# A change to a kernel

A Trainium2 kernel in Tile. Each change is traced through the code before it is run; then its result is given, and at the end why.

## The inputs

From the reference program:

~~~python
D_MODEL = 1024
BATCH = 1
SEQ = 256
DEPTH = 4
N_MIXERS = 3
N_A = (DEPTH + 2) // 3
N_B = (DEPTH + 1) // 3
N_C = DEPTH // 3
EPS = 1e-6
GM_CHUNK = 128
GM_GROUPS = 8
GM_INNER = 2 * D_MODEL
GM_GROUP_DIM = GM_INNER // GM_GROUPS
MLA_HEADS = 8
MLA_Q_RANK = D_MODEL // 4
MLA_KV_RANK = D_MODEL // 8
MLA_NOPE = 128
MLA_ROPE = 64
MLA_V = 128
ROPE_THETA = 10000.0
ATTN_BLOCK = 128
HG_HEADS = 8
HG_DK = 128
HG_DV = D_MODEL // HG_HEADS
HG_CHUNK = 64
FF_DIM = 2816
CONV_W = 3
kernel_name = 'hybrid_gmlp_mla_hgrn2_convffn_adaln'
~~~

The reference program's inputs, by name, type and shape:

~~~text
x: float32 [1, 256, 1024]
c: float32 [1, 1024]
positions: int32 [1, 256]
ada_w: float32 [4, 1024, 6144]
ada_b: float32 [4, 6144]
mix_norm_g: float32 [4, 1024]
ffn_norm_g: float32 [4, 1024]
gm_w_in: float32 [2, 1024, 4096]
gm_ln_g: float32 [2, 2048]
gm_ln_b: float32 [2, 2048]
gm_w_s: float32 [2, 8, 128, 128]
gm_b_s: float32 [2, 8, 128]
gm_w_out: float32 [2, 2048, 1024]
mla_w_a: float32 [1, 1024, 448]
mla_q_norm_g: float32 [1, 256]
mla_kv_norm_g: float32 [1, 128]
mla_w_qb: float32 [1, 256, 1536]
mla_w_kvb: float32 [1, 128, 2048]
mla_w_o: float32 [1, 1024, 1024]
hg_lb: float32 [4, 1024]
hg_w_in: float32 [1, 1024, 4096]
hg_norm_g: float32 [1, 128]
hg_w_o: float32 [1, 1024, 1024]
ff_w_up: float32 [4, 1024, 5632]
ff_conv_w: float32 [4, 3, 5632]
ff_conv_b: float32 [4, 5632]
ff_w_down: float32 [4, 2816, 1024]
final_g: float32 [1024]
~~~

## The kernel

This version passes the check below. Parts that the changes do not touch are left out, as marked.

~~~python
import contextlib
import math
from contextlib import ExitStack
import numpy as np
import concourse.bass as bass
from concourse import mybir
F32 = mybir.dt.float32
F32R = mybir.dt.float32r
I32 = mybir.dt.int32
U8 = mybir.dt.uint8
AF = mybir.ActivationFunctionType
ALU = mybir.AluOpType
AX = mybir.AxisListType
PSUM = bass.MemoryType.PSUM
D = 1024
S = 256
L = 4
P = 128
KC = D // P
EPS = 1e-6
NF = 22
GI = 2048
NRAW = 5
GAPS = [3, 0, 5, 4, 7, 3, 4, 0]
GAPW = 7
GAPBIG = 4
LAST = 2
GCH = 6
KOUT = 1
VVAT = (1, 1)
ESACT = 1
OUTS = ((0, 0, 4), (0, 4, 4), (1, 0, 4), (1, 4, 4))
CONVAT = (3,)
SQACT = [3, 7]
WARM = 12
FIRST = "a0 d v0 a1 a2 d v1 a3 v2 a4 d v3 a5 v4 a6 d v5 a7 v6 p v7"
DMA_AHEAD = 1
LAG = 2
OLAG = 1
ROPE = 1
MLA_ADA = 6
HGF = 2
HGO = "o0 o1 s0 a0 o2 s1 a1 n0 o3 s2 n1 w0 s3 n2 w1 n3 w2 w3"
ENDLAG = 1
STLAG = 3
ADA_P = [(0, 5), (1, 2), (1, 3), (2, 4), (2, 5), (3, 1), (3, 3), (3, 4), (3, 5)]
ADA_D = [(0, 2), (0, 3), (0, 4), (1, 0), (1, 1), (1, 4), (1, 5), (2, 0), (2, 1), (2, 2), (2, 3), (3, 0), (3, 2)]
RATE = {("mix", 0): (0.05, 0.4), ("u", 0): (0.1, 0.9), ("go", 0): (0.35, 0.7), ("up", 0): (0.05, 0.05),
        ("dn", 0): (0.0, 0.8), ("mix", 1): (1.85, 0.6), ("up", 1): (0.05, 0.2), ("dn", 1): (0.0, 0.85),
        ("mix", 2): (0.05, 0.4), ("lev", 2): (0.9, 0.25), ("hout", 2): (0.25, 1.05), ("up", 2): (0.0, 0.15),
        ("dn", 2): (0.1, 1.0), ("mix", 3): (0.1, 1.6), ("u", 3): (0.05, 1.5), ("go", 3): (0.2, 1.25),
        ("up", 3): (0.35, 0.0), ("dn", 3): (0.0, 0.7)}
MAGIC = 12582912.0
TWO_PI = 2.0 * math.pi
_COLS = {}
_n = 0
for _name, _w in (("mix_g", 32), ("ada_b", 192), ("ffn_g", 32), ("final_g", 8), ("qg", 2), ("kvg", 1),
                  ("gmlb", 32), ("lb", 32), ("hgn", 1)):
    _COLS[_name] = _n
    _n += _w
NPRM = _n
def col(name, i=0):
    return _COLS[name] + i
def consts():
    c = {}
    sel = np.zeros((P, 4), np.float32)
    sel[np.arange(4) * 32, np.arange(4)] = 1.0
    c["sel"] = sel
    c["ident"] = np.eye(P, dtype=np.float32)
    p = np.arange(P) % 32
    t = np.arange(32)
    m = np.zeros((P, 6, 32), np.int32)
    m[:, 0] = p[:, None] == t[None, :]
    for i, s in enumerate((1, 2, 4, 8, 16)):
        same = (p[:, None] // (2 * s)) == (t[None, :] // (2 * s))
        m[:, 1 + i] = same & ((p[:, None] // s) % 2 == 0) & ((t[None, :] // s) % 2 == 1)
    c["gmask"] = m
    inv = (10000.0 ** (-np.arange(0, 64, 2) / 64.0)).astype(np.float32)
    r = np.arange(P)
    c["freq"] = np.stack([inv[r % 32], np.where(r % 64 < 32, -1.0, 1.0).astype(np.float32)], 1).astype(np.float32)
    return c
def build(ctx, tc, A, out, stages=None):
# ... lines 83 to 86 left out
    one = ctx.enter_context(tc.tile_pool(name="one", bufs=1))
    wp = ctx.enter_context(tc.tile_pool(name="wp", bufs=1))
    tp = ctx.enter_context(tc.tile_pool(name="tp", bufs=1))
    pp = ctx.enter_context(tc.tile_pool(name="pp", bufs=1, space=PSUM))
    def big(name, shape=(P, 2048), dt=F32):
        return tp.tile(list(shape), dt, tag="big", name=name, bufs=10)
    def t1(name, w=256, dt=F32):
        return tp.tile([P, w], dt, tag="t1", name=name, bufs=6)
    def t2(name, shape=(P, 512), dt=F32):
        return tp.tile(list(shape), dt, tag="t2", name=name, bufs=3)
    def sm(name, w, dt=F32):
        return tp.tile([P, w], dt, tag="sm", name=name, bufs=6)
    def acc(name, shape=(P, 512)):
        return pp.tile(list(shape), F32, tag="acc", name=name, bufs=4)
    def misc(name, shape=(P, 512)):
        return pp.tile(list(shape), F32, tag="misc", name=name, bufs=3)
    x = one.tile([P, KC, S], F32, name="x")
    prm = one.tile([P, NPRM], F32, name="prm")
    for i in range(2):
        nc.sync.dma_start(x[:, 4 * i : 4 * i + 4, :], A["x"][:, 4 * i : 4 * i + 4, :])
    cin = one.tile([P, 8], F32, name="cin")
    nc.scalar.dma_start(cin[:], A["c"])
    n0, n1 = _COLS["ada_b"] + 48, _COLS["lb"]
    nc.scalar.dma_start(prm[:, :n0], A["prm"][:, :n0])
    sel = one.tile([P, 4], F32, name="sel")
    nc.scalar.dma_start(sel[:], A["sel"])
    ident = one.tile([P, P], F32, name="ident")
    gmask = one.tile([P, 6, 32], U8, name="gmask")
    freq = one.tile([P, 2], F32, name="freq")
    def late_consts():
        with tc.issue_after(state["lastdma"]):
            nc.sync.dma_start(prm[:, n1:], A["prm"][:, n1:])
            nc.sync.dma_start(ident[:], A["ident"])
            nc.sync.dma_start(freq[:], A["freq"])
            gm32 = t1("gm32", 192, I32)
            nc.sync.dma_start(gm32[:], A["gmask"].rearrange("p a b -> p (a b)"))
        dve.tensor_copy(gmask[:], gm32[:].rearrange("p (a b) -> p a b", a=6))
    onesw = one.tile([P, P], F32, name="ones")
    pool.memset(onesw[:], 1.0)
    ones = onesw[:, 0:32]
    epsc = one.tile([P, 1], F32, name="epsc")
    pool.memset(epsc[:], EPS)
    cact = one.tile([P, 8], F32, name="cact")
    act.activation(cact[:], cin[:], AF.Silu)
    def crep(kc):
        return cact[:, kc : kc + 1].broadcast_to([P, 32])
    plan = []
    def want(aps):
        plan.extend(aps)
    state = {"dma": 0, "conv": 0, "use": 0, "ahead": 2, "chain": (), "left": 99, "tag": "raw", "p": 0.0, "d": 0.0, "gap": 0, "rate": {"p": 0.0, "d": 0.0}}
    raws = []
    ready = []
    halves = []
    def dma_next():
        ap, n = plan[state["dma"]]
        raw = wp.tile([P, 2048], F32, tag="raw", name=f"raw{state['dma']}", bufs=NRAW)
        state["dma"] += 1
        if state["dma"] == 1:
            nc.sync.dma_start(raw[:, :1024], ap[:, :1024])
            raw_, ap = raw[:, 1024:], ap[:, 1024:]
        else:
            raw_ = raw[:, :n]
        i = nc.sync.dma_start(raw_, ap)
        state["lastdma"] = getattr(i, "ins", i)
        raws.append((raw, n))
    def conv_half():
        if not halves:
            if state["dma"] == state["conv"]:
                if state["dma"] == len(plan):
                    return
                dma_next()
            raw, n = raws.pop(0)
            ready.append([])
            halves.extend((raw, o, min(1024, n - o), state["conv"]) for o in range(0, n, 1024))
            state["conv"] += 1
        raw, o, w, n = halves.pop(0)
        wh = wp.tile([P, 1024], F32R, tag="wh", name=f"wh{n}_{o}", bufs=5)
        wl = wp.tile([P, 1024], F32R, tag="wl", name=f"wl{n}_{o}", bufs=5)
        with contextlib.ExitStack() as es:
            for ins in state["chain"]:
                es.enter_context(tc.issue_after(ins))
            act.copy(wh[:, :w], raw[:, o : o + w])
            i = dve.tensor_tensor(wl[:, :w], raw[:, o : o + w], wh[:, :w].bitcast(F32), op=ALU.subtract)
            state["sub"] = getattr(i, "ins", i)
        ready[-1].append((wh, wl))
    def unit(ahead=None, more=DMA_AHEAD):
        u = state["use"]
        ahead = state["ahead"] if ahead is None else ahead
        while state["dma"] < min(len(plan), u + ahead + (more if u else 0)):
            dma_next()
        while state["conv"] < min(len(plan), u + ahead) or halves:
            conv_half()
        state["use"] += 1
        r = ready.pop(0)
        pacing()
        return r
    def pace(kind, l, left=None, tag=None):
        state["rate"] = dict(zip("pd", RATE[kind, l]))
        state["gap"] = GAPS[2 * l + (kind in ("up", "dn"))]
        if left is not None:
            state["left"] = left
        if tag is not None:
            state["tag"] = tag
    def hl(parts, o, n):
        i, r = divmod(o, 1024)
        return parts[i][0][:, r : r + n], parts[i][1][:, r : r + n]
    def mm3(ps, lh, ll, rh, rl, start, stop):
        pe.matmul(ps, lh, rh, start=start, stop=False)
        pe.matmul(ps, lh, rl, start=False, stop=False)
        i = pe.matmul(ps, ll, rh, start=False, stop=stop)
        state["mm"] = getattr(i, "ins", i)
        return i
    mod = one.tile([P, L, 48], F32, name="mod")
    amul = one.tile([P, L, 2, 8], F32, name="amul")
    gate = one.tile([P, L, 2, 8], F32, name="gate")
    def mod_post(l, b0, n):
        part, c = divmod(b0, 8)
        m = mod[:, l, b0 : b0 + n]
        if part in (1, 4):
            name = "mix_g" if part == 1 else "ffn_g"
            g = prm[:, col(name, l * 8 + c) : col(name, l * 8 + c) + n]
            dve.scalar_tensor_tensor(amul[:, l, part // 4, c : c + n], m, 1.0, g, op0=ALU.add, op1=ALU.mult)
        elif part in (2, 5):
            dve.tensor_scalar_add(gate[:, l, part // 5, c : c + n], m, 1.0)
    def mod_store(l, b0, n, ps):
        tr = t1("adat", 32 * n)
        dve.transpose(tr[:], ps)
        c0 = col("ada_b", l * 48 + b0)
        dve.tensor_tensor(mod[:, l, b0 : b0 + n], tr[:].rearrange("p (b i) -> p b i", i=32)[:, :, 0], prm[:, c0 : c0 + n], op=ALU.add)
        mod_post(l, b0, n)
    late = []
    pend = [None, None]
    adaps = pp.tile([P, 2, 256], F32, tag="ada", name="adaps", bufs=1)
    def ada_tile(name, shape):
        if state["tag"] == "big":
            return big(name, shape)
        return wp.tile(list(shape), F32, tag="raw", name=name, bufs=NRAW)
    def ada_tensor(l, u):
        def load(i):
            raw = ada_tile(f"adaw{l}_{u}_{i}", (P, 2, 4, 256))
            nc.sync.dma_start(raw[:].rearrange("p a b c -> p (a b c)"), A["adap"][ADA_P.index((l, u)), i])
            def run():
                h = ADA_P.index((l, u)) % 2
                ps = adaps[:, h, :]
                if i == 0 and pend[h] in late:
                    late.remove(pend[h])
                    pend[h][1]()
                for k in range(2):
                    kc = 2 * i + k
                    for j in range(4):
                        pe.matmul(ps[32 * j : 32 * j + 32, :], crep(kc), raw[:, k, j, :], start=kc == 0, stop=kc == KC - 1,
                                  tile_position=(0, 32 * j))
                if i == 3:
                    pend[h] = (state["use"], lambda: mod_store(l, 8 * u, 8, ps), (l, u))
                    late.append(pend[h])
            return run
        return [lambda i=i: load(i) for i in range(4)]
    def ada_vector(l, u):
        cur_ = {}
        def load(g, half):
            raw = ada_tile(f"adaw{l}_{u}_{g}{half}", (P, 4, 512))
            nc.sync.dma_start(raw[:].rearrange("p a b -> p (a b)"), A["adad"][ADA_D.index((l, u)), g, half])
            def run():
                if half == 0:
                    cur_[g] = tp.tile([P, 512], F32, tag="aacc", name=f"aacc{l}_{u}{g}", bufs=1)
                t = cur_[g]
                for k in range(4):
                    kc = 4 * half + k
                    if kc == 0:
                        dve.tensor_scalar_mul(t[:], raw[:, k, :], cact[:, kc : kc + 1])
                    else:
                        dve.scalar_tensor_tensor(t[:], raw[:, k, :], cact[:, kc : kc + 1], t[:], op0=ALU.mult, op1=ALU.add)
                def end():
                    ps = misc(f"adv{l}_{u}{g}", (P, P))
                    with tc.issue_after(state["mm"]):
                        for j in range(4):
                            pe.matmul(ps[32 * j : 32 * j + 32, :], ones, t[:, P * j : P * j + P], start=True, stop=True,
                                      tile_position=(0, 32 * j))
                    mod_store(l, 8 * u + 4 * g, 4, ps[:])
                if half == 1:
                    late.append((state["use"] + ENDLAG, end, (l, u)))
            return run
        return [lambda g=g, h=h: load(g, h) for g in range(2) for h in range(2)]
    firsts = {}
    def ada_first(l, c):
        raw = wp.tile([P, KC, 4, 64], F32, tag="raw", name=f"adaf{c}", bufs=NRAW)
        nc.sync.dma_start(raw[:].rearrange("p a b c -> p (a b c)"), A["ada0"][l, c])
        ps = misc(f"adaf{c}", (P, 64))
        with contextlib.ExitStack() as es:
            if "pe" in firsts:
                es.enter_context(tc.issue_after(firsts["pe"]))
            for kc in range(KC):
                for j in range(4):
                    i = pe.matmul(ps[32 * j : 32 * j + 32, :], crep(kc), raw[:, kc, j, :], start=kc == 0, stop=kc == KC - 1,
                                  tile_position=(0, 32 * j))
            firsts["pe"] = getattr(i, "ins", i)
        firsts[c] = ps
    def first_store(l, c):
        tr = t1(f"adaft{c}", 64)
        dve.transpose(tr[:], firsts[c][:])
        for e in range(2):
            b = 8 * e + c
            dve.tensor_tensor(mod[:, l, b : b + 1], tr[:, 32 * e : 32 * e + 1], prm[:, col("ada_b", l * 48 + b) : col("ada_b", l * 48 + b) + 1],
                              op=ALU.add)
        mod_post(l, 8 + c, 1)
    todo = {"p": [], "d": []}
    loaded = {"p": [], "d": []}
    owner = {"p": [], "d": []}
    def ada_load(m):
        if todo[m]:
            loaded[m].append((state["use"], todo[m].pop(0)(), state["tag"] == "big"))
    def ada_run(m):
        if not loaded[m]:
            ada_load(m)
        if loaded[m]:
            loaded[m].pop(0)[1]()
            owner[m].pop(0)
    def flush(upto=None, mid=0):
        for e in list(late):
            if e[0] - mid < state["use"] if upto is None else e[2] <= upto:
                late.remove(e)
                e[1]()
    def need(l, u):
        for m in "pd":
            while owner[m] and min(owner[m]) <= (l, u):
                ada_run(m)
        flush((l, u))
    def pacing():
# ... lines 315 to 317 left out
        for m in "pd":
            while loaded[m] and loaded[m][0][0] + 2 <= state["use"] and not (m == "p" and left <= GAPW):
                ada_run(m)
        for m in "pd":
# ... lines 322 to 326 left out
        if left <= GAPW and len(loaded["p"]) < state["gap"]:
            tag, state["tag"] = state["tag"], "big" if sum(e[2] for e in loaded["p"]) < GAPBIG else "raw"
            ada_load("p")
            state["tag"] = tag
    def stat_add(ps, sq, first, last):
        for j in range(4):
            pe.matmul(ps[32 * j : 32 * j + 32, :64], ones, sq[:, 64 * j : 64 * j + 64], start=first, stop=last,
                      tile_position=(0, 32 * j))
    def stat_new(name):
        return misc(name, (P, 64))
    def rms_bc(ps, n, name, pieces=1):
        sd = sm(f"sd{name}", 64)
        i0 = act.activation(sd[:], ps[:], AF.Sqrt, bias=epsc[:], scale=1.0 / n)
        rs = sm(f"rs{name}", 64)
        i1 = dve.reciprocal(rs[:], sd[:])
        state["chain"] = (getattr(i0, "ins", i0), getattr(i1, "ins", i1))
        bc = [misc(f"bc{name}", (P, S // pieces)) for i in range(pieces)]
        for j in range(4):
            i, o = divmod(64 * j, S // pieces)
            pe.matmul(bc[i][:, o : o + 64], sel[:, j : j + 1].broadcast_to([P, P]), rs[:], start=True, stop=True)
        return bc[0] if pieces == 1 else bc
    cur = {"sq": []}
    def square_chunk(c):
# ... lines 350 to 356 left out
        if c == 0:
            act.activation(sm("warm", 1)[:], sq[:, 0:1], AF.Sqrt)
        cur["sq"].append((sq, c))
        while len(cur["sq"]) > (STLAG if c < KC - 1 else 0):
            sq, i = cur["sq"].pop(0)
            stat_add(cur["st"], sq, i == 0, i == KC - 1)
    hh = one.tile([P, KC, S], F32R, name="hh")
    hlo = one.tile([P, KC, S], F32R, name="hlo")
    def modulate_chunk(l, which, c, bc):
        b = 24 * which + c
        sh = mod[:, l, b : b + 1]
        t = t1("nt")
        dve.scalar_tensor_tensor(t[:], x[:, c, :], amul[:, l, which, c : c + 1], bc, op0=ALU.mult, op1=ALU.mult)
        act.activation(hh[:, c, :], t[:], AF.Identity, bias=sh)
        dve.scalar_tensor_tensor(hlo[:, c, :], t[:], sh, hh[:, c, :].bitcast(F32), op0=ALU.add, op1=ALU.subtract)
    def modulated(l, which):
        bc = rms_bc(cur["st"], D, f"n{l}{which}")
        while loaded["p"]:
            ada_run("p")
        need(l, 1 + 3 * which)
        for c in range(KC):
            modulate_chunk(l, which, c, bc[:])
            if c in CONVAT:
                conv_half()
    def residual(l, which, c, ps):
        need(l, 2 + 3 * which)
        dve.scalar_tensor_tensor(x[:, c, :], ps, gate[:, l, which, c : c + 1], x[:, c, :], op0=ALU.mult, op1=ALU.add)
        square_chunk(c)
    def split(h, lo, src):
        act.copy(h, src)
        dve.tensor_tensor(lo, src, h.bitcast(F32), op=ALU.subtract)
    def pair(name, apart):
        if apart:
            return [acc(f"{name}a", (P, S))[:], misc(f"{name}b", (P, S))[:]]
        t = acc(name, (P, 2, S))
        return [t[:, 0, :], t[:, 1, :]]
    def hilo(name, n):
        t = [[], []]
        for i in range((n + 7) // 8):
            for e in range(2):
                t[e].append(big(f"{name}{'hl'[e]}{i}", (P, 8, S), F32R))
        def view(e):
            def at_(c, w=1):
                v = t[e][c // 8]
                return v[:, c % 8, :] if w == 1 else v[:, c % 8 : c % 8 + w, :]
            return at_
        return view(0), view(1)
    def proj_pair(src_h, src_l, nk, name, outer=False):
        w = unit()
        ps = acc(name, (P, 2, S))
# ... lines 407 to 419 left out
    def proj_tok(blocks, name, sink, b0=0):
        for b in range(b0, blocks):
            ps = [acc(f"{name}{b}{t}") for t in range(2)]
            for half in range(2):
                w = unit()
                for k in range(4):
                    kc = half * 4 + k
                    a, bl = hl(w, k * 512, 512)
                    for t in range(2):
                        mm3(ps[t][:], hh[:, kc, t * P : t * P + P], hlo[:, kc, t * P : t * P + P], a, bl, kc == 0, kc == KC - 1)
                    if k == 1:
                        flush(mid=1)
            for t in range(2):
                sink(b, t, ps[t])
    def proj_tok_first(name, sink, start=None):
        ps = [acc(f"{name}{i}") for i in range(4)]
        def chunk(kc):
            if kc % 2 == 0:
                firsts["w"] = unit(1, 0) if start else unit(2)
            with contextlib.ExitStack() as es:
                if start and kc < KC - 1:
                    es.enter_context(tc.issue_after(firsts["pe"]))
                for b in range(2):
                    a, bl = hl(firsts["w"], (kc % 2) * 1024 + b * 512, 512)
                    for t in range(2):
                        mm3(ps[2 * b + t][:], hh[:, kc, t * P : t * P + P], hlo[:, kc, t * P : t * P + P], a, bl, kc == 0, kc == KC - 1)
            firsts["pe"] = state["mm"]
        if start:
            start(chunk)
        else:
            for kc in range(KC):
                chunk(kc)
        for i in range(4):
            sink(i // 2, i % 2, ps[i])
    hk = lambda k: hh[:, k, :]
    lk = lambda k: hlo[:, k, :]
    def gmlp_units(j):
        want([(A["gmv"][j, i], 2048) for i in range(8)])
        want([(A["gmu"][j, i], 2048) for i in range(8)])
        want([(A["gmo"][j, i], 2048) for i in range(8)])
    def gmlp(l, j, start=None):
        v = [big(f"v{t}") for t in range(2)]
        sums = sm("vsum", 8)
        def sink(b, t, ps):
            i = act.activation(v[t][:, 512 * b : 512 * b + 512], ps[:], AF.Gelu_apprx_tanh, accum_out=sums[:, 4 * t + b : 4 * t + b + 1])
            state["gelu"] = getattr(i, "ins", i)
# ... lines 466 to 471 left out
        def squares(q):
            for t in range(2):
                jk = t2("jk")
                act.activation(jk[:], v[t][:, 512 * q : 512 * q + 512], AF.Square, bias=nsh[:, t : t + 1],
                               accum_out=ss[:, 4 * t + q : 4 * t + q + 1])
        dve.tensor_reduce(nsh[:], sums[:].rearrange("p (t q) -> p t q", t=2)[:, :, 0:3], axis=AX.X, op=ALU.add)
        dve.tensor_scalar_mul(nsh[:], nsh[:], -4.0 / (3 * GI))
        for q in range(3):
# ... lines 480 to 494 left out
        for h in range(2):
            ps = misc("rsum")
            pe.matmul(ps[:], onesw[:], wr[:, 0, 4 * h : 4 * h + 4, :].rearrange("p g t -> p (g t)"), start=True, stop=True)
            act.copy(rsum[:, 4 * h : 4 * h + 4, :].rearrange("p g t -> p (g t)"), ps[:])
        wsp = big("wsp", (P, 2, 8, P))
# ... lines 500 to 502 left out
        rs = sm("vrs", 2)
        dve.tensor_reduce(mu[:], sums[:].rearrange("p (t q) -> p t q", t=2), axis=AX.X, op=ALU.add)
        dve.tensor_scalar_mul(nmu[:], mu[:], -1.0 / GI)
        with tc.issue_after(state["gelu"]):
            warm = act.activation(sm("warm", 1)[:], epsc[:], AF.Sqrt)
        squares(3)
        dve.tensor_tensor(mu[:], nmu[:], nsh[:], op=ALU.subtract)
        dve.tensor_tensor(mu[:], mu[:], mu[:], op=ALU.mult)
        dve.tensor_reduce(var[:], ss[:].rearrange("p (t q) -> p t q", t=2), axis=AX.X, op=ALU.add)
        dve.scalar_tensor_tensor(var[:], var[:], 1.0 / GI, mu[:], op0=ALU.mult, op1=ALU.subtract)
        root = act.activation(rs[:], var[:], AF.Sqrt, bias=epsc[:])
# ... lines 514 to 517 left out
        for q in range(4):
            sl = slice(512 * q, 512 * q + 512)
            for t in range(2):
                dve.scalar_tensor_tensor(v[t][:, sl], v[t][:, sl], nmu[:, t : t + 1], Gb[:, sl], op0=ALU.add, op1=ALU.mult)
        yh, yl = hilo("y", 16)
        pace("u", l)
        for i in range(8):
# ... lines 525 to 527 left out
            u = t2("u", (P, 2, S))
            with tc.issue_after(getattr(root, "ins", root)):
                act.activation(u[:], ps[:], AF.Gelu_apprx_tanh)
            g = i
# ... lines 532 to 583 left out
    def mla_units():
        want([(A["mla_a"][0], 2048), (A["mla_a"][1], 2048)])
        want([(A["mla_qb"][i], 2048) for i in range(2)])
        want([(A["mla_kvb"], 2048)])
        want([(A["mla_o"][i], 2048) for i in range(4)])
# ... lines 589 to 620 left out
        def rope(dst, a, b):
            ta, tb = t1("ra"), t1("rb")
            dve.tensor_tensor(ta[:], a, cs, op=ALU.mult)
            dve.tensor_tensor(tb[:], b, sn, op=ALU.mult)
            dve.tensor_tensor(dst, ta[:], tb[:], op=ALU.add)
# ... lines 626 to 634 left out
        for half in range(2):
# ... lines 636 to 653 left out
        def values(b, w=w):
            for t in range(2):
                ps = acc("vv")
                a, bl = hl(w, 1024 + 512 * b, 512)
                mm3(ps[:], ch[:, 2, t * P : t * P + P], cl[:, 2, t * P : t * P + P], a, bl, True, True)
                act.copy(vv[:, t, 512 * b : 512 * b + 512], ps[:])
# ... lines 660 to 688 left out
        def turn(h, e):
            pt = misc("pt")
            for i in range(3):
                pe.transpose(pt[:, i * P : i * P + P], e[:, i * P : i * P + P], ident[:])
            pts = t2("pts", (P, 384))
            act.copy(pts[:], pt[:, :384])
            pts_[h] = pts
        def weigh(h):
            pts = pts_.pop(h)
            po = misc("po", (P, S))
            hs = slice(h * P, h * P + P)
            pe.matmul(po[:, 0:P], vv[:, 0, hs], pts[:, 0:P], start=True, stop=True)
            pe.matmul(po[:, P:S], vv[:, 0, hs], pts[:, P : 2 * P], start=True, stop=False)
            pe.matmul(po[:, P:S], vv[:, 1, hs], pts[:, 2 * P : 3 * P], start=False, stop=True)
            split(yh(h), yl(h), po[:])
# ... lines 704 to 721 left out
        def __init__(self, l, yh, yl):
            self.l, self.yh, self.yl = l, yh, yl
            self.ps = None
        def step(self, i):
            w = unit(LAST if i == 3 else None)
            if i == 0:
                self.ps = [v for t in range(4) for v in pair(f"wo{t}", False)]
            order = [(k, t) for k in range(2) for t in range(8)] if i < 3 else [(k, t) for t in range(8) for k in range(2)]
            for k, t in order:
                a, b = hl(w, (k * 8 + t) * P, P)
                kc = 2 * i + k
                mm3(self.ps[t], a, b, self.yh(kc), self.yl(kc), kc == 0 and t % 2 == 0, kc == KC - 1 and t % 2 == 1)
            if i == 3:
                for t in range(8):
                    residual(self.l, 0, t, self.ps[t])
    def hg_units():
        for n in ("hg_f", "hg_q", "hg_i", "hg_g", "hg_o"):
            want([(A[n][i], 2048) for i in range(4)])
    def hg_bounds():
        lbp = prm[:, col("lb") : col("lb") + 32].rearrange("p (d h) -> p d h", d=4)
        mx = one.tile([P, 8], F32, name="lbmx")
        with tc.issue_after(state["sub"]):
            dve.tensor_tensor(mx[:], lbp[:, 0], lbp[:, 1], op=ALU.max)
        dve.tensor_tensor(mx[:], mx[:], lbp[:, 2], op=ALU.max)
        dve.tensor_tensor(mx[:], mx[:], lbp[:, 3], op=ALU.max)
        e = one.tile([P, 4, 8], F32, name="lbe")
# ... lines 748 to 750 left out
        su = one.tile([P, 8], F32, name="lbsu")
        dve.tensor_tensor(su[:], e[:, 0], e[:, 1], op=ALU.add)
        dve.tensor_tensor(su[:], su[:], e[:, 2], op=ALU.add)
        dve.tensor_tensor(su[:], su[:], e[:, 3], op=ALU.add)
        dve.reciprocal(su[:], su[:])
        for d in range(4):
            dve.tensor_tensor(e[:, d], e[:, d], su[:], op=ALU.mult)
        lb = one.tile([P, 2, 8], F32, name="lb")
        dve.tensor_tensor(lb[:, 0], e[:, 0], e[:, 1], op=ALU.add)
        dve.tensor_tensor(lb[:, 0], lb[:, 0], e[:, 2], op=ALU.add)
        dve.tensor_tensor(lb[:, 0], lb[:, 0], e[:, 0], op=ALU.subtract)
        dve.tensor_scalar(lb[:, 1], lb[:, 0], -1.0, 1.0, op0=ALU.mult, op1=ALU.add)
        return lb
    def hgrn(l):
# ... lines 765 to 778 left out
        for i in range(4):
            s_ = slice(2 * i, 2 * i + 2)
            with tc.issue_after(getattr(sig, "ins", sig)):
                act.activation(Pt[:, s_, :], St[:, s_, :], AF.Ln)
            dve.tensor_scalar(k[:, s_, :], St[:, s_, :], -1.0, 1.0, op0=ALU.mult, op1=ALU.add)
        for i in range(4):
            ps = proj_pair(hk, lk, KC, "hq")
# ... lines 786 to 789 left out
        def halves(t, m):
            v = t.rearrange("p h (n two m) -> p (h n) two m", two=2, m=m)
            return v[:, :, 0, :], v[:, :, 1, :]
        def grams(kx, qx, idx):
            ps = misc("gram", (P, 16, 32))
            for h in range(8):
                for b in range(8):
                    j, blk = b % 4, b // 4
                    pe.matmul(ps[32 * j : 32 * j + 32, h * 2 + blk, :], kx[:, h, 32 * b : 32 * b + 32], qx[:, h, 32 * b : 32 * b + 32],
                              start=True, stop=True, tile_position=(0, 32 * j))
            dve.copy_predicated(a32, gmask[:, idx, :].unsqueeze(1).broadcast_to([P, 16, 32]), ps[:])
        def sums(prod, n, dst, mask):
            ps = misc("psum", (P, 16, n))
            v = prod.rearrange("p (a j i) -> p a j i", a=16, j=4)
            for j in range(4):
                pe.matmul(ps[32 * j : 32 * j + 32], ones, v[:, :, j, :], start=True, stop=True, tile_position=(0, 32 * j))
            dve.copy_predicated(dst, mask.unsqueeze(1).broadcast_to([P, 16, n]), ps[:])
        iv = big("hi", (P, 2, D))
        sg = big("hsg", (P, 8, S))
        def isink(b, t, ps):
            act.copy(iv[:, t, 512 * b : 512 * b + 512], ps[:])
        def gpair(i):
            ps = proj_pair(hk, lk, KC, "hg")
            act.copy(sg[:, 2 * i : 2 * i + 2, :], ps[:])
# ... lines 814 to 821 left out
        while m <= 128:
# ... lines 823 to 838 left out
            if m < 128:
# ... lines 840 to 843 left out
                else:
                    dve.tensor_tensor(Sf, Sf, Ps[:, :, m - 1 : m].broadcast_to([P, n, m]), op=ALU.add)
                dve.tensor_tensor(Ps, Ps, Pf[:, :, m - 1 : m].broadcast_to([P, n, m]), op=ALU.add)
            if m == 1:
                sums(pr, 16, a32.rearrange("p a (i two) -> p a i two", two=2)[:, :, :, 1], gmask[:, 1, :].rearrange("p (i two) -> p i two", two=2)[:, :, 1])
            elif m <= 16:
                grams(qk, qk, 1 + lev)
            elif m == 32:
                ps = misc("g32", (P, 16, 32))
                for h in range(8):
                    for blk in range(2):
                        for j in (0, 2):
                            o = blk * P + 32 * j
                            pe.matmul(ps[32 * j : 32 * j + 32, h * 2 + blk, :], qk[:, h, o : o + 32], qk[:, h, o + 32 : o + 64],
                                      start=True, stop=True, tile_position=(0, 32 * j))
                for j in (0, 2):
                    dve.tensor_copy(at[32 * j : 32 * j + 32, :, 32 * j + 32 : 32 * j + 64], ps[32 * j : 32 * j + 32])
            elif m == 64:
                for e in range(2):
                    ps = misc("g64", (P, 8, 64))
                    for hb in range(8):
                        h, blk = (8 * e + hb) // 2, hb % 2
                        pe.matmul(ps[:64, hb, :], qk[:, h, blk * P : blk * P + 64], qk[:, h, blk * P + 64 : blk * P + P], start=True, stop=True)
                    dve.tensor_copy(at[0:64, 8 * e : 8 * e + 8, 64:128], ps[:64])
            else:
                for e in range(2):
                    ps = misc("g128", (P, 4, P))
                    for h in range(4):
                        pe.matmul(ps[:, h, :], qk[:, 4 * e + h, 0:P], qk[:, 4 * e + h, P:S], start=True, stop=True)
                    act.copy(ato[:, 4 * e : 4 * e + 4, :], ps[:])
            if m == 16:
# ... lines 875 to 878 left out
            elif m >= 16:
                gpair(lev - 4)
                if lev == 7:
                    act.activation(sg[:], sg[:], AF.Silu)
                    act.activation(sm("warm", 1)[:], sg[:, 0, 0:1], AF.Square)
                    act.activation(sm("warm", 1)[:], k[:, 0, 0:1], AF.Sqrt)
# ... lines 885 to 889 left out
        def recur(i):
            ps = (acc if i < 2 else misc)("o", (P, 2, S))
            s2 = slice(2 * i, 2 * i + 2)
            for g in range(2):
                h = 2 * i + g
                hs = slice(h * P, h * P + P)
                pe.matmul(ps[:, g, 0:P], iv[:, 0, hs], at[:, 2 * h, :], start=True, stop=True)
                pe.matmul(ps[:, g, P:S], iv[:, 0, hs], ato[:, h, :], start=True, stop=False)
                pe.matmul(ps[:, g, P:S], iv[:, 1, hs], at[:, 2 * h + 1, :], start=False, stop=True)
            sq = t2("osq", (P, 512))
            act.activation(sq[:], ps[:].rearrange("p g t -> p (g t)"), AF.Square)
            dve.tensor_tensor(o_[:, s2, :], ps[:], sg[:, s2, :], op=ALU.mult)
            sqs[i] = sq
        def root(i):
            st = misc("hst", (P, P))
            for j in range(4):
                pe.matmul(st[32 * j : 32 * j + 32, :], ones, sqs[i][:, P * j : P * j + P], start=True, stop=True, tile_position=(0, 32 * j))
            sd = t1("osd", P)
            act.activation(sd[:], st[:], AF.Sqrt, bias=epsc[:], scale=1.0 / P)
            dve.reciprocal(sd[:], sd[:])
            sqs[i] = sd
        def normed(i):
            sd = sqs[i]
            s2 = slice(2 * i, 2 * i + 2)
            bc = misc("obc", (P, 2, S))
            for j in range(4):
                pe.matmul(bc[:].rearrange("p g t -> p (g t)")[:, P * j : P * j + P], sel[:, j : j + 1].broadcast_to([P, P]), sd[:],
                          start=True, stop=True)
            dve.scalar_tensor_tensor(o_[:, s2, :], o_[:, s2, :], prm[:, col("hgn") : col("hgn") + 1], bc[:], op0=ALU.mult, op1=ALU.mult)
            split(yh(2 * i, 2), yl(2 * i, 2), o_[:, s2, :])
        sqs = {}
        pace("hout", l)
        for step in HGO.split():
            {"o": recur, "s": root, "n": normed, "w": wo.step, "a": lambda i: ada_run("p") if i < HGF else None}[step[0]](int(step[1]))
    convs = {}
    def conv_load(l):
        convs[l] = tp.tile([P, 176], F32, tag="cwb", name=f"cwb{l}", bufs=2)
        with tc.issue_after(state["lastdma"]):
            nc.sync.dma_start(convs[l][:], A["cwb"][l])
    def ffn_units(l):
        want([(A["up"][l, i], 2048) for i in range(NF)])
        for piece in range(3):
            want([(A[f"dn{piece}"][l, i], 2048 if piece < 2 else 1536) for i in range(4)])
    def ffn(l):
        gh, gl = hilo("g", NF)
        for c in range(NF):
            ps = proj_pair(hk, lk, KC, f"up{c}", c < KOUT)
            ys = []
            for e in range(2):
# ... lines 939 to 941 left out
                act.activation(y[:], ps[:, e, :], AF.Identity, bias=b, scale=w[2])
                dve.scalar_tensor_tensor(y[:, 1:], ps[:, e, : S - 1], w[1], y[:, 1:], op0=ALU.mult, op1=ALU.add)
                dve.scalar_tensor_tensor(y[:, 2:], ps[:, e, : S - 2], w[0], y[:, 2:], op0=ALU.mult, op1=ALU.add)
                ys.append(y)
            act.activation(ys[0][:], ys[0][:], AF.Silu)
            g = t1("g")
            dve.tensor_tensor(g[:], ys[0][:], ys[1][:], op=ALU.mult)
# ... lines 949 to 953 left out
        for piece in range(3):
            n = (8, 8, 6)[piece]
            for i in range(4):
                w = unit(LAST if piece == 2 and i == 3 else None)
                if piece == 0:
                    pss.append(pair(f"dn{i}", i == 3))
                for g in range(2):
                    for k in range(n):
                        kc = piece * 8 + k
                        a, b = hl(w, (g * n + k) * P, P)
                        mm3(pss[i][g], a, b, gh(kc), gl(kc), kc == 0 and (g == 0 or i == 3), kc == NF - 1 and (g == 1 or i == 3))
                    if g == 0:
                        flush(mid=1)
                if piece == 2:
                    for g in range(2):
                        residual(l, 1, 2 * i + g, pss[i][g])
    def final():
        y = big("fo", (P, KC, S))
        for c in range(KC):
            act.activation(y[:, c, :], x[:, c, :], AF.Identity, scale=prm[:, col("final_g", c) : col("final_g", c) + 1])
        bc = rms_bc(cur["st"], D, "fin", 2)
        for i, (e, c, w) in enumerate(OUTS):
            t = slice(P * e, P * e + P)
            v = y[:, c : c + w, t]
            dve.tensor_tensor(v, v, bc[e][:].unsqueeze(1).broadcast_to([P, w, P]), op=ALU.mult)
            (nc.scalar if i % 2 else nc.sync).dma_start(out[:, c : c + w, t], v)
    for kind, l in stages:
        if kind == "mix":
            if l % 3 == 0:
                gmlp_units(l // 3)
            elif l == 1:
                mla_units()
            else:
                hg_units()
        elif kind == "ffn":
            ffn_units(l)
    kind0, l0 = stages[0]
    quick = kind0 == "mix" and l0 % 3 == 0
    if not quick:
        nc.sync.dma_start(prm[:, n0:n1], A["prm"][:, n0:n1])
    warm = misc("warmup", (P, P))
    for i in range(WARM):
        pe.matmul(warm[:], onesw[:], onesw[:], start=True, stop=True)
    sq0 = big("sq0", (P, KC, S))
    for c in range(KC):
        if c in SQACT:
            act.activation(sq0[:, c, :], x[:, c, :], AF.Square)
        else:
            dve.tensor_tensor(sq0[:, c, :], x[:, c, :], x[:, c, :], op=ALU.mult)
    act.activation(sm("warm", 1)[:], sq0[:, SQACT[-1], 0:1], AF.Sqrt)
    cur["st"] = stat_new("st")
    for c in range(KC):
        stat_add(cur["st"], sq0[:, c, :], c == 0, c == KC - 1)
    for m, units in (("p", ADA_P), ("d", ADA_D)):
        for l, u in units:
            todo[m] += (ada_tensor if m == "p" else ada_vector)(l, u)
            owner[m] += [(l, u)] * 4
    early = True
    for kind, l in stages:
        if kind != "fin" and not quick and early:
            early = False
            late_consts()
        if kind == "mix":
            if not quick:
                conv_load(l)
                pace("mix", l, {0: 24, 1: 9, 2: 20}[l % 3], {0: "raw", 1: "big", 2: "raw"}[l % 3])
            if l % 3 == 0:
                if quick:
                    quick = False
                    ada_first(l, 0)
                    bc0 = rms_bc(cur["st"], D, "n0")
                    def start(chunk):
                        for step in FIRST.split():
                            if step == "d":
                                dma_next()
                                continue
                            if step == "p":
                                with tc.issue_after(state["lastdma"]):
                                    nc.sync.dma_start(prm[:, n0:n1], A["prm"][:, n0:n1])
                                conv_load(l)
                                continue
                            c = int(step[1])
                            if step[0] == "a":
                                if c:
                                    ada_first(l, c)
                                first_store(l, c)
                                modulate_chunk(l, 0, c, bc0[:])
                            else:
                                chunk(c)
                    gmlp(l, l // 3, start)
                else:
                    modulated(l, 0)
                    gmlp(l, l // 3)
            elif l == 1:
                modulated(l, 0)
                mla(l)
            else:
                modulated(l, 0)
                hgrn(l)
        elif kind == "ffn":
            modulated(l, 1)
            pace("up", l, 33, "big")
            ffn(l)
        else:
            final()
    if stages[-1][0] != "fin":
        nc.sync.dma_start(out, x[:])
def pack(i):
    f = {k: np.ascontiguousarray(np.asarray(v)) for k, v in i.items()}
    def cols(v):
        return v.reshape(-1, P).T
    def bt(W, tiles, per):
        K = W.shape[0]
        t = np.stack([W[:, c] for c in tiles])
        t = t.reshape(len(tiles) // per, per, K // P, P, P).transpose(0, 3, 1, 2, 4)
        return np.ascontiguousarray(t).reshape(len(tiles) // per, P, per * K)
    def at(W):
        n = W.shape[1] // 512
        t = W.reshape(2, 4, P, n, 512).transpose(3, 0, 2, 1, 4)
        return np.ascontiguousarray(t).reshape(n * 2, P, 2048)
    def atk(W):
        return np.ascontiguousarray(W.reshape(4, 2, P, D).transpose(0, 2, 1, 3)).reshape(4, P, 2048)
    def rng(a, n):
        return np.arange(a, a + n)
    r = consts()
    r["x"] = np.ascontiguousarray(f["x"][0].T.reshape(KC, P, S).transpose(1, 0, 2))
    r["prm"] = np.ascontiguousarray(np.concatenate(
        [cols(f[k]) for k in ("mix_norm_g", "ada_b", "ffn_norm_g", "final_g", "mla_q_norm_g", "mla_kv_norm_g", "gm_ln_b",
                              "hg_lb", "hg_norm_g")], 1))
    r["cwb"] = np.stack([np.concatenate([cols(f["ff_conv_w"][l]), cols(f["ff_conv_b"][l])], 1) for l in range(L)])
    aw = f["ada_w"]
    r["c"] = np.ascontiguousarray(cols(f["c"]))
    ap = aw.reshape(L, 4, 2, P, 6, 8, 4, 32)
    r["adap"] = np.stack([ap[l, :, :, :, u].transpose(0, 2, 1, 4, 3, 5).reshape(4, P, 2048) for l, u in ADA_P])
    ad = aw.reshape(L, 2, 4, P, 6, 2, 4, 4, 32)
    r["adad"] = np.stack([ad[l, :, :, :, u].transpose(3, 0, 2, 1, 5, 4, 6).reshape(2, 2, P, 2048) for l, u in ADA_D])
    r["ada0"] = np.ascontiguousarray(aw[:1, :, :2048].reshape(1, KC, P, 2, 8, 4, 32).transpose(0, 4, 2, 1, 5, 3, 6)).reshape(1, 8, P, 2048)
    r["pos"] = np.ascontiguousarray(np.broadcast_to(f["positions"], (P, S)))
    wi = f["gm_w_in"]
    r["gmu"] = np.stack([bt(w, [rng(t * P, P) for t in range(16)], 2) for w in wi])
    r["gmv"] = np.stack([np.concatenate([atk(w[:, GI : GI + D]), at(w[:, GI + D :])]) for w in wi])
    r["gmo"] = np.stack([bt(w, [rng(t * P, P) for t in range(8)], 1) for w in f["gm_w_out"]])
    r["gmg"] = f["gm_ln_g"]
    r["gmbs"] = f["gm_b_s"].reshape(2, -1)
    r["gmws"] = np.ascontiguousarray(f["gm_w_s"].transpose(0, 3, 1, 2))
    wa = f["mla_w_a"][0]
    x1, x2 = rng(384, 32), rng(416, 32)
    ta = [rng(0, P), rng(P, P), rng(256, P), np.concatenate([x1, x2, x1, x2]), np.concatenate([x2, x1, x2, x1])]
    r["mla_a"] = bt(wa, ta[:4], 2)
    wq = f["mla_w_qb"][0]
    tq = [rng(h * 192, P) for h in range(8)]
    for hp in range(4):
        a = [rng((2 * hp + e) * 192 + 128 + o, 32) for e, o in ((0, 0), (0, 32), (1, 0), (1, 32))]
        tq += [np.concatenate(a), np.concatenate([a[1], a[0], a[3], a[2]])]
    r["mla_qb"] = bt(wq, tq, 8)
    wk = f["mla_w_kvb"][0].reshape(P, 8, 2, P)
    r["mla_kvb"] = np.ascontiguousarray(wk.transpose(0, 2, 1, 3)).reshape(P, 2048)
    r["mla_o"] = atk(f["mla_w_o"][0])
    hw = f["hg_w_in"][0]
    for n, o in (("hg_q", 0), ("hg_f", D), ("hg_g", 3 * D)):
        r[n] = bt(hw, [rng(o + t * P, P) for t in range(8)], 2)
    r["hg_i"] = at(hw[:, 2 * D : 3 * D])
    r["hg_o"] = atk(f["hg_w_o"][0])
    up = [rng((t // 2 + NF * (t % 2)) * P, P) for t in range(2 * NF)]
    r["up"] = np.stack([bt(w, up, 2) for w in f["ff_w_up"]])
    dn = [rng(t * P, P) for t in range(8)]
    for p, (a, b) in enumerate(((0, 1024), (1024, 2048), (2048, 2816))):
        r[f"dn{p}"] = np.stack([bt(w[a:b], dn, 2) for w in f["ff_w_down"]])
    return r
def kernel(**inputs):
# ... lines 1124 to 1128 left out
    aps = {k: nc.dram_tensor(k, a.shape, mybir.dt.from_np(a.dtype), kind="ExternalInput").ap() for k, a in arrays.items()}
    out = nc.dram_tensor("out", (P, KC, S), F32, kind="ExternalOutput").ap()
    with tile.TileContext(nc) as tc, ExitStack() as ctx:
        build(ctx, tc, aps, out)
    r = run_bass_kernel_spmd(nc, [arrays], core_ids=[0])
    y = r.results[0]["out"]
    return np.ascontiguousarray(y.transpose(2, 1, 0)).reshape(1, S, D)
~~~

## The check

Each version is built for the chip and then run in the instruction-level simulator with its race detector on. The run must end, and the outputs must be finite and agree with the reference within bounds. A version can fail by a data race, a semaphore race, a deadlock, NaN or inf, wrong values, a read of memory that it has not written, or a refusal by the build. The simulator fills memory that was never written with NaN and refuses most reads of bytes that still belong to an earlier tile. Tile gives a tile its slot at its first write; tiles of one tag take their slots in the order in which the code first writes them, while other ready work may be reordered; a deadlock over slots is found when the kernel is built. The race detector takes semaphore waits and drains, with what follows from them, as order. Queue order serves between TensorE's matmuls and transposes, except in the row-tile case below; on another engine it does not order a compute instruction's write after an earlier compute instruction's read, whatever the distance. It also counts as data races, when nothing orders them, two engines on one PSUM bank and 32-partition quadrant, reads included; two matmuls from different row tiles of one tiling mode into one bank and quadrant; and two Pool instructions in which different Q7 cores both read or both write the same 16 partitions, the cores being counted from each operand's start partition. A wait on an engine's compute instruction covers its earlier compute instructions. Most reads of SBUF or PSUM bytes last written under another tensor's name are refused, padding included.

## Change 1, to the kernel above

~~~diff
--- before.py
+++ after.py
@@ -41,7 +41,6 @@
 MLA_ADA = 6
 HGF = 2
 HGO = "o0 o1 s0 a0 o2 s1 a1 n0 o3 s2 n1 w0 s3 n2 w1 n3 w2 w3"
-ENDLAG = 1
 STLAG = 3
 ADA_P = [(0, 5), (1, 2), (1, 3), (2, 4), (2, 5), (3, 1), (3, 3), (3, 4), (3, 5)]
 ADA_D = [(0, 2), (0, 3), (0, 4), (1, 0), (1, 1), (1, 4), (1, 5), (2, 0), (2, 1), (2, 2), (2, 3), (3, 0), (3, 2)]
@@ -121,6 +120,7 @@
             gm32 = t1("gm32", 192, I32)
             nc.sync.dma_start(gm32[:], A["gmask"].rearrange("p a b -> p (a b)"))
         dve.tensor_copy(gmask[:], gm32[:].rearrange("p (a b) -> p a b", a=6))
+        late_c()
     onesw = one.tile([P, P], F32, name="ones")
     pool.memset(onesw[:], 1.0)
     ones = onesw[:, 0:32]
@@ -130,6 +130,11 @@
     act.activation(cact[:], cin[:], AF.Silu)
     def crep(kc):
         return cact[:, kc : kc + 1].broadcast_to([P, 32])
+    cbc = one.tile([P, D], F32, name="cbc")
+    def late_c():
+        with tc.issue_after(state["lastdma"]):
+            nc.sync.dma_start(cbc[:], A["cb"])
+        act.activation(cbc[:], cbc[:], AF.Silu)
     plan = []
     def want(aps):
         plan.extend(aps)
@@ -242,31 +247,19 @@
             return run
         return [lambda i=i: load(i) for i in range(4)]
     def ada_vector(l, u):
-        cur_ = {}
-        def load(g, half):
-            raw = ada_tile(f"adaw{l}_{u}_{g}{half}", (P, 4, 512))
-            nc.sync.dma_start(raw[:].rearrange("p a b -> p (a b)"), A["adad"][ADA_D.index((l, u)), g, half])
+        def load(i):
+            raw = ada_tile(f"adaw{l}_{u}_{i}", (P, 2, D))
+            nc.sync.dma_start(raw[:].rearrange("p a b -> p (a b)"), A["adad"][ADA_D.index((l, u)), i])
             def run():
-                if half == 0:
-                    cur_[g] = tp.tile([P, 512], F32, tag="aacc", name=f"aacc{l}_{u}{g}", bufs=1)
-                t = cur_[g]
-                for k in range(4):
-                    kc = 4 * half + k
-                    if kc == 0:
-                        dve.tensor_scalar_mul(t[:], raw[:, k, :], cact[:, kc : kc + 1])
-                    else:
-                        dve.scalar_tensor_tensor(t[:], raw[:, k, :], cact[:, kc : kc + 1], t[:], op0=ALU.mult, op1=ALU.add)
-                def end():
-                    ps = misc(f"adv{l}_{u}{g}", (P, P))
-                    with tc.issue_after(state["mm"]):
-                        for j in range(4):
-                            pe.matmul(ps[32 * j : 32 * j + 32, :], ones, t[:, P * j : P * j + P], start=True, stop=True,
-                                      tile_position=(0, 32 * j))
-                    mod_store(l, 8 * u + 4 * g, 4, ps[:])
-                if half == 1:
-                    late.append((state["use"] + ENDLAG, end, (l, u)))
+                for e in range(2):
+                    b = 8 * u + 2 * i + e
+                    c0 = col("ada_b", l * 48 + b)
+                    dve.tensor_tensor_reduce(raw[:, e, :], raw[:, e, :], cbc[:], 1.0, prm[:, c0 : c0 + 1], ALU.mult, ALU.add,
+                                             mod[:, l, b : b + 1])
+                if i == 3:
+                    mod_post(l, 8 * u, 8)
             return run
-        return [lambda g=g, h=h: load(g, h) for g in range(2) for h in range(2)]
+        return [lambda i=i: load(i) for i in range(4)]
     firsts = {}
     def ada_first(l, c):
         raw = wp.tile([P, KC, 4, 64], F32, tag="raw", name=f"adaf{c}", bufs=NRAW)
@@ -1085,8 +1078,9 @@
     r["c"] = np.ascontiguousarray(cols(f["c"]))
     ap = aw.reshape(L, 4, 2, P, 6, 8, 4, 32)
     r["adap"] = np.stack([ap[l, :, :, :, u].transpose(0, 2, 1, 4, 3, 5).reshape(4, P, 2048) for l, u in ADA_P])
-    ad = aw.reshape(L, 2, 4, P, 6, 2, 4, 4, 32)
-    r["adad"] = np.stack([ad[l, :, :, :, u].transpose(3, 0, 2, 1, 5, 4, 6).reshape(2, 2, P, 2048) for l, u in ADA_D])
+    r["adad"] = np.stack([np.ascontiguousarray(aw[l, :, u * D : u * D + D].T).reshape(4, 2, P, D).transpose(0, 2, 1, 3).reshape(4, P, 2048)
+                          for l, u in ADA_D])
+    r["cb"] = np.ascontiguousarray(np.broadcast_to(f["c"], (P, D)))
     r["ada0"] = np.ascontiguousarray(aw[:1, :, :2048].reshape(1, KC, P, 2, 8, 4, 32).transpose(0, 4, 2, 1, 5, 3, 6)).reshape(1, 8, P, 2048)
     r["pos"] = np.ascontiguousarray(np.broadcast_to(f["positions"], (P, S)))
     wi = f["gm_w_in"]
~~~

### Trace

1. The diff, in order.
- `ENDLAG` goes; its only printed user was `late.append((state["use"] + ENDLAG, end, (l, u)))`, removed as well.
- `late_consts` gains a last line, `late_c()`.
- New SBUF tile `cbc` of [P, 1024] F32, 4 KiB per partition, pool `one`. `late_c` loads it from `A["cb"]` and applies `Silu` in place.
- `ada_vector` is rewritten: four loads (P, 2, 1024) in tag `raw` or `big`; `run` makes two `dve.tensor_tensor_reduce` per load, reading `raw`, `cbc` and `prm` and writing `raw` and `mod`. Tag `aacc` (2 KiB), the `misc` tile `adv...`, its four matmuls and its `mod_store` go.
- `pack`: `adad` gets a new layout, and `cb` is new.

2. Layout of `adad`. For (l, u), `aw[l, :, u*D : u*D+D].T` is [output, input]. `reshape(4, 2, P, D)` puts output 256*i + 128*e + p at [i, e, p]; `transpose(0, 2, 1, 3)` gives [i, p, e, input], flattened to (4, P, 2048). The load takes `A["adad"][ADA_D.index((l, u)), i]`, [P, 2048], matching `raw` viewed as "p (a b)" with a = 2, b = 1024. For u = 2, i = 0, e = 0, b = 16: partition p holds the weights of output 2048 + p. Column 16 of `mod[:, l]` is outputs 2048..2175. For i = 3, e = 1, b = 23: outputs 2944..3071. Each index agrees.

3. Layout of `cb`. `c` has 1024 values with BATCH = 1, so `broadcast_to(f["c"], (P, D))` puts input d at column d of every partition. The reduction runs over the free dimension, which is the input dimension, so no partition crossing is needed. With `prm[:, c0 : c0 + 1]` as the starting value and ADD as the second operation, the result is bias plus dot product, as the earlier `mod_store` gave. The sum of 1024 fp32 products changes only in order.

4. Operands. `raw`, `cbc`, `prm` and `mod` are all in SBUF, start at partition 0 and are fp32. No input pair starts in different quadrants, so the hang rule of the Trainium skill's VectorE page is not met. The output over `raw[:, e, :]` coincides exactly with its first input, element for element, and is a two-tensor operation, which that page gives no 2-port mode; no shifted overlap arises. The Trainium skill does not say what `tensor_tensor_reduce` accepts by argument order; nothing printed contradicts the call.

5. Space. `cbc` adds 4096 bytes and `aacc` frees 2048 per partition. The growth is 2 KiB and left-out lines hold further tiles, so no total can be formed.

6. Slots. Each unit still makes four loads of 8 KiB in the same tags, released after `run`. `owner` gets `[(l, u)] * 4` and each `ada_run` pops one, matching the four closures. The PSUM tag `misc` loses a user, and the `late` entry disappears, so `flush((l, u))` finds nothing for d units. Is the result still complete at `need`? `while owner[m] and min(owner[m]) <= (l, u): ada_run(m)` runs all four, and `mod_post(l, 8 * u, 8)` comes at i = 3, after the eight columns. Parts 1 and 4 use `g` of eight columns at c = 0; parts 2 and 5 fill eight gate columns. This closes.

7. Who reads `prm` early? For l = 0 the bias columns lie below `n0 = _COLS["ada_b"] + 48`, loaded by `nc.scalar.dma_start(prm[:, :n0], A["prm"][:, :n0])`. For l >= 1 the columns below `n1` come at step "p" of `FIRST`. `ffn_g` is also needed for (0, 4); `ffn_g` follows `ada_b` in `_COLS` and lies in n0:n1, so step "p" covers it before any d unit of the u phase. This closes.

8. Who writes `cbc`, and when? The only printed writer is `late_c`, and its only printed caller is `late_consts`. That in turn is called under `if kind != "fin" and not quick and early:`. The case to walk is the full model with `("mix", 0)` first; then `quick = kind0 == "mix" and l0 % 3 == 0` is True. Stage loop, first trip: kind = "mix", l = 0, `not quick` is False, so `late_consts` is skipped. The trip enters `if quick: quick = False`, then `gmlp(l, l // 3, start)`. Steps of `FIRST` handle only d, p, a and v; "p" loads `prm` and the convolution weights, not `cbc`. Second trip: kind = "ffn", l = 0, `quick` now False and `early` True: `late_consts()` runs, and only there is `cbc` first written.

9. Does a d unit run during the first trip? `ADA_D` begins (0, 2), (0, 3), (0, 4). `gmlp` calls `pace("u", l)` with RATE ("u", 0) = (0.1, 0.9), and there is RATE ("go", 0) = (0.35, 0.7). Eight units at 0.9 and eight at 0.7 make 12.8, about the 12 loads of those three d units. `pacing` is partly left out, but its printed part runs a load once it is two units old: `loaded[m][0][0] + 2 <= state["use"]`. More firmly, `residual(0, 0, c, ps)` begins with `need(l, 2 + 3 * which)`, that is `need(0, 2)`; if `min(owner["d"])` is still (0, 2) there, `ada_run("d")` is forced. The lines of `gmlp` that hold its residual are left out. Yet `gate[:, 0, 0]` is used nowhere printed except in `residual`, and the mixer must add into `x` before the ffn stage begins, so part (0, 2) has to be computed within the first trip.

10. Could Tile move the load ahead? Tile derives the dependencies from the order in which the code traces accesses. At the first `tensor_tensor_reduce` for (0, 2), `cbc` has no writer yet; the later DMA is at most a write after that read. So the later DMA is ordered behind the read, never before it. The previous code read `cact` here, written by `act.activation(cact[:], cin[:], AF.Silu)` at the start, and `onesw`, also early. Neither had this exposure.

11. What remains. `late_c` itself is sound: `state["lastdma"]` exists by the ffn stage, the DMA is followed in trace order by the `Silu` that reads and rewrites `cbc`, and units (1, 0) onwards would read filled bytes. Only the d units that run before the second trip are affected.

12. Weighing. The layout, the index arithmetic and the slots hold. The certain fault is the read of `cbc` in the mixer of layer 0, before its first write in program order; it does not depend on timing. The bytes were never written, so the read itself should be refused, ahead of any NaN arriving in `gate` and `x`. The uncertain remainder is the argument form of the new instruction and whether a left-out line loads `cbc` earlier. The forecast is a read of memory never written.

Verdict before the run: it reads memory that it has not written, or goes out of bounds (chance of passing: 4 in 100).

### Result

The version read memory that it had not written, or went out of bounds.

~~~text
RuntimeError: Attempt to read data for sbuf tensor cbc_85 (id: 16) accessed memory that's uninitialized
~~~

## Trying a fix

Steps 8 and 9 found this fault. The message's `cbc_85` is the tile `cbc`, read by the d units of layer 0 while its only writer, `late_c`, waits for the second trip. The repair calls `late_c` at step "p" of `FIRST`, once `lastdma` exists, and skips the later repeat.

~~~diff
--- before.py
+++ after.py
@@ -121,5 +121,6 @@
             nc.sync.dma_start(gm32[:], A["gmask"].rearrange("p a b -> p (a b)"))
         dve.tensor_copy(gmask[:], gm32[:].rearrange("p (a b) -> p a b", a=6))
-        late_c()
+        if "cbc" not in state:
+            late_c()
     onesw = one.tile([P, P], F32, name="ones")
     pool.memset(onesw[:], 1.0)
@@ -136,4 +137,5 @@
             nc.sync.dma_start(cbc[:], A["cb"])
         act.activation(cbc[:], cbc[:], AF.Silu)
+        state["cbc"] = True
     plan = []
     def want(aps):
@@ -1024,4 +1026,5 @@
                                 with tc.issue_after(state["lastdma"]):
                                     nc.sync.dma_start(prm[:, n0:n1], A["prm"][:, n0:n1])
+                                late_c()
                                 conv_load(l)
                                 continue
~~~

Both writes of `cbc` now precede `pace("u", 0)` and `need(0, 2)` in program order, and the rates are still 0.0 up to step "p", so every d unit follows them. No tile is added, so space is unchanged. The version already built, which speaks for the call form. The remaining risk is a second fault behind the refused read: the values or the accumulated output of `tensor_tensor_reduce` have not yet been seen. A pass is likely. Chance of passing: 85 in 100.

The patched version passed the check.

The pass confirms that `cbc` is now filled ahead of its readers in this run, which starts with the layer 0 mixer; the patched version was not run on a chip. It cures the fault and gives up only the later load. That every d unit follows step "p" rests partly on left-out lines of `pacing` and of `gmlp`, where `start` is passed on. The guard on `state["cbc"]` was not tested alone; without it `late_consts` would load again.

## Why change 1 failed

A tile's writer has to be traced before its first reader, because Tile takes dependencies from the traced order and cannot put a later writer in front. Before the change the d units read `cact` and `onesw`, both written in the setup. The fault is real on a chip too: it would multiply by whatever the bytes held and put the wrong result in `gate`.

The trace in hindsight. The forecast was right. Step 8 decided it, by walking `quick` through the first two trips, and step 9 supplied the early reader, run by `pacing` or at the latest by `need(0, 2)`. The recount agrees: 8 × 0.9 + 8 × 0.7 = 12.8 against 12 loads, and b = 23 starts at output 2944.

Step 9 rested on left-out lines of `gmlp` and `pacing` for where the residual and the loads fall. The message confirms that a read came before any write, though it does not name the reading instruction. The pass of the patched version settles the doubts of steps 4 and 5: the argument form of `tensor_tensor_reduce` is accepted and gives values within bounds, and the 2 KiB of growth fits.

To carry over. When a change adds a buffer that is filled by a deferred setup function, walk the first trip of the stage loop with its flags and check that the call is traced before the earliest reader, including readers forced by an on-demand helper such as `need`.
